# A change to a kernel

A Trainium2 kernel in raw Bass for eight cores. Each change is traced through the code before it is run; then its result is given, and at the end why.

## The inputs

From the reference program:

~~~python
D_MODEL = 1024
BATCH = 8
SEQ = 2048
DEPTH = 1
GRID_W = 64
CTX_LEN = 256
LRU_WIDTH = 1024
LRU_HEADS = 8
LRU_HEAD_DIM = LRU_WIDTH // LRU_HEADS
LRU_C = 8.0
CONV_WIDTH = 4
CONV_PAD_LEFT = 2
CONV_PAD_RIGHT = CONV_WIDTH - 1 - CONV_PAD_LEFT
FOURIER_WIDTH = 512
FOURIER_GROUPS = 4
FOURIER_GROUP_DIM = FOURIER_WIDTH // FOURIER_GROUPS
N_BRANCHES = 2
IN_COLS = 2 * LRU_WIDTH + FOURIER_WIDTH + N_BRANCHES * D_MODEL
D_FF = 4 * D_MODEL
N_MOD = 6
EPS = 1e-6
POS_MAX_PERIOD = 10000.0
def setup_inputs(seed: int = 0) -> dict:
    key = jax.random.key(seed)
    ks = jax.random.split(key, 24)
    f32 = jnp.float32
    nrm = lambda k, shape, fan_in: jax.random.normal(k, shape, f32) * (fan_in ** -0.5)
    u = jax.random.uniform(ks[12], (DEPTH, 2, LRU_WIDTH), f32, minval=0.9, maxval=0.999)
    s = u ** (1.0 / LRU_C)
    lam = jnp.log(s) - jnp.log1p(-s)
    return {
        "x": jax.random.normal(ks[0], (BATCH, SEQ, D_MODEL), f32),
        "c": jax.random.normal(ks[1], (BATCH, D_MODEL), f32),
        "ctx": jax.random.normal(ks[2], (BATCH, CTX_LEN, D_MODEL), f32),
        "c_ctx": jax.random.normal(ks[3], (D_MODEL,), f32),
        "w_mod": nrm(ks[4], (DEPTH, D_MODEL, N_MOD * D_MODEL), D_MODEL),
        "b_mod": 0.01 * jax.random.normal(ks[5], (DEPTH, N_MOD * D_MODEL), f32),
        "g_mix": 1.0 + 0.05 * jax.random.normal(ks[6], (DEPTH, D_MODEL), f32),
        "w_in": nrm(ks[7], (DEPTH, D_MODEL, IN_COLS), D_MODEL),
        "conv_w": nrm(ks[8], (DEPTH, CONV_WIDTH, LRU_WIDTH), CONV_WIDTH),
        "conv_b": 0.01 * jax.random.normal(ks[9], (DEPTH, LRU_WIDTH), f32),
        "w_a": nrm(ks[10], (DEPTH, 2, LRU_HEADS, LRU_HEAD_DIM, LRU_HEAD_DIM), LRU_HEAD_DIM),
        "b_a": 0.01 * jax.random.normal(ks[11], (DEPTH, 2, LRU_WIDTH), f32),
        "w_x": nrm(ks[13], (DEPTH, 2, LRU_HEADS, LRU_HEAD_DIM, LRU_HEAD_DIM), LRU_HEAD_DIM),
        "b_x": 0.01 * jax.random.normal(ks[14], (DEPTH, 2, LRU_WIDTH), f32),
        "lam": lam,
        "w_lru_out": nrm(ks[15], (DEPTH, LRU_WIDTH, D_MODEL), LRU_WIDTH),
        "w_f_out": nrm(ks[16], (DEPTH, FOURIER_WIDTH, D_MODEL), FOURIER_WIDTH),
        "w_out": nrm(ks[17], (DEPTH, D_MODEL, D_MODEL), D_MODEL),
        "g_mlp": 1.0 + 0.05 * jax.random.normal(ks[18], (DEPTH, D_MODEL), f32),
        "w1": nrm(ks[19], (DEPTH, D_MODEL, D_FF), D_MODEL),
        "w2": nrm(ks[20], (DEPTH, D_FF, D_MODEL), D_FF),
        "g_final": 1.0 + 0.05 * jax.random.normal(ks[21], (D_MODEL,), f32),
    }
~~~

## The kernel

This version passes the check below. Parts that the changes do not touch are left out, as marked.

~~~python
import math
import numpy as np
import ml_dtypes
from contextlib import ExitStack
import concourse.bass as bass
import concourse.mybir as mybir
from concourse.bass_utils import run_bass_kernel_spmd
F32 = mybir.dt.float32
BF16 = mybir.dt.bfloat16
AF = mybir.ActivationFunctionType
ALU = mybir.AluOpType
T = 2048
D = 1024
CT = 256
TL = CT + T
XL = TL + CT
EPS = 1e-6
NV = 176
GMOD1, GMOD1C, GMOD2, HGT1 = 0, 8, 16, 24
HBA, HBX, HCS, NQ, QQ, EPSC = 32, 48, 64, 80, 81, 82
V_C, V_CC, V_BM, V_GMIX, V_GMLP, V_CW, V_CB, V_BA, V_BX, V_LAM, V_GF = 0, 8, 16, 64, 72, 80, 112, 120, 136, 152, 168
XOFF = [0] + [CT + b * 512 for b in range(4)]
BLEN = [CT, 512, 512, 512, 512]
DOFF = [XOFF, [T] + [b * 512 for b in range(4)]]
BO = (2, 3, 0, 1)
SUMS = (0, 4, 8, 10, 12, 16)
# ... lines 27 to 35 stand in the diff
W1B = (0, 1, 4, 5)
W2B = (2, 3, 6)
FORD = tuple(range(8)) + tuple(range(16, 32)) + tuple(range(8, 16))
KB = 1024
def build_program():
    nc = bass.Bass("TRN2", target_bir_lowering=False)
    def din(name, shape, dt=F32):
        return nc.dram_tensor(name, shape, dt, kind="ExternalInput").ap()
    x_d = din("x", [4, 128, 8, 512])
    ctx_d = din("ctx", [128, 8, CT])
    pos_d = din("pos", [128, 384])
    vecs_d = din("vecs", [128, NV])
    wma_d = din("wma", [4, 128, 8, 512])
    wmb_d = din("wmb", [16, 128, 2, 8, 128])
    win_d = din("win", [20, 128, 8, 128])
    wg1_d = din("wg1", [4, 128, 2, 8, 128])
    wg2_d = din("wg2", [8, 128, 8, 128])
    wg_d = din("wg", [8, 128, 4, 128])
    wlru_d = din("wlru", [4, 128, 2, 8, 128])
    wfo_d = din("wfo", [8, 128, 4, 128])
    wout_d = din("wout", [2, 128, 4, 8, 128])
    w1_d = din("w1", [8, 128, 4, 8, 128])
    w2_d = din("w2", [8, 128, 32, 128])
    fc_d = din("fc", [128, 256], BF16)
    ct_d = din("ctab", [2, 128, 4, 512], BF16)
    st_d = din("stab", [2, 128, 4, 512], BF16)
    alt_d = din("alt", [128, 2], BF16)
    midrow_d = din("midrow", [1, 512], BF16)
    identf_d = din("identf", [128, 128], F32)
    out_d = nc.dram_tensor("out", [4, 128, 8, 512], F32, kind="ExternalOutput").ap()
    x1_d = nc.dram_tensor("x1_scr", [4, 128, 8, 512], F32, kind="Internal").ap()
    banks = [nc.alloc_psum_tensor("bank%d" % i, [128, 512], F32) for i in range(8)]
# ... lines 68 to 84 left out
    vecs = keep("vecs", [128, NV], F32)
# ... lines 86 to 138 left out
    for d in range(2):
        thr.append(at("thr%d" % d, [128, TL], F32, o))
        aa.append(at("aa%d" % d, [128, TL], F32, o + 4 * TL))
        o += 8 * TL
    mult = [at("mult%d" % d, [128, TL], BF16, o + d * 2 * TL) for d in range(2)]
    o += 4 * TL
    thi = [at("thi%d" % d, [128, TL], BF16, o + d * 2 * TL) for d in range(2)]
    o += 4 * TL
    xc1 = at("xc1", [128, XL], BF16, o)
    o += 2 * XL
    xc = [xc0, xc1]
# ... lines 150 to 208 left out
    pe_u, a_mir, v_fold, v_quad, v_umid = sem("pe_u"), sem("a_mir"), sem("v_fold"), sem("v_quad"), sem("v_umid")
    pe_z, a_z, v_z, pe_zm, a_zm = sem("pe_z"), sem("a_z"), sem("v_z"), sem("pe_zm"), sem("a_zm")
    pe_p, pe_q, pe_ny, a_p, a_ny, v_yf = sem("pe_p"), sem("pe_q"), sem("pe_ny"), sem("a_p"), sem("a_ny"), sem("v_yf")
    pe_f, v_f, p_dg = sem("pe_f"), sem("v_f"), sem("p_dg")
    pe_g, a_g, a_exp, a_sqg, a_mult = (
        sem("pe_g"), sem("a_g"), sem("a_exp"), sem("a_sqg"), sem("a_mult"))
    v_t1, v_bt, v_h, v_hs, v_yl = sem("v_t1"), sem("v_bt"), sem("v_h"), sem("v_hs"), sem("v_yl")
    pe_g2, a_g2, pe_fo, v_t2 = sem("pe_g2"), sem("a_g2"), sem("pe_fo"), sem("v_t2")
    pe_uy, a_uy, pe_mm, v_mm = sem("pe_uy"), sem("a_uy"), sem("pe_mm"), sem("v_mm")
    v_hv2 = sem("v_hv2")
    pe_g1, a_g1, pe_l, v_tm, v_mg = sem("pe_g1"), sem("a_g1"), sem("pe_l"), sem("v_tm"), sem("v_mg")
    p_xp, pe_o, v_x1, a_sq2, v_acc2 = sem("p_xp"), sem("pe_o"), sem("v_x1"), sem("a_sq2"), sem("v_acc2")
    pe_s2, a_rt2, a_rs2, v_xn2, a_h2 = sem("pe_s2"), sem("a_rt2"), sem("a_rs2"), sem("v_xn2"), sem("a_h2")
    pe_1, a_1, v_1 = sem("pe_1"), sem("a_1"), sem("v_1")
    pe_2, v_2, a_sq3, v_acc3 = sem("pe_2"), sem("v_2"), sem("a_sq3"), sem("v_acc3")
    pe_s3, a_rt3, a_rs3, v_fin = sem("pe_s3"), sem("a_rt3"), sem("a_rs3"), sem("v_fin")
    ring, place = [], {}
    def piece(kind, i, s, n):
        place[kind, i] = len(ring)
        ring.append((s, n))
    def piece4(kind, i, bs=range(4)):
        s = {"fo": v_t2, "g2": a_g2, "uy": a_uy}[kind]
        for b in bs:
            piece(kind, 4 * i + b, s, 4 * i + b + 1)
    def mods_before(h, j):
        return sum(sum(m) for m in MODS[:h]) + sum(MODS[h][:j])
    def piece_mod(h, j):
        if MODS[h][j]:
            piece("mod", mods_before(h, j), v_mm, mods_before(h, j) + 1)
    piece4("g2", 0)
    piece4("fo", 0)
    piece_mod(0, 2)
    for h in range(1, 8):
        piece4("uy", h - 1)
        if h == 7:
            piece4("uy", 7)
        piece_mod(h, 0)
        if h == 6:
            piece4("fo", 5)
        piece4("g2", h, range(2 if h == 7 else 0, 4))
        piece_mod(h, 1)
        if h != 5:
            piece4("fo", h)
        piece_mod(h, 2)
        if h == 6:
            piece4("g2", 7, range(2))
    assert mods_before(7, 2) == 16
    def g1_at(b, dc):
        return 8 * (dc // 4) + 4 * b + dc % 4 if b < 2 else 8 * b + dc
    def g1_bank(i):
        return banks[G1B[i % 6] if i < 16 else 4 + i % 2]
    def yv(h):
        return yt[:, :, h, :]
    def sp_prog(e):
        e.dma_start(out=vecs[:], in_=vecs_d).then_inc(d_vec, 16)
        e.dma_start(out=pos[:], in_=pos_d).then_inc(d_pos, 16)
        e.dma_start(out=identf[:], in_=identf_d).then_inc(d_id, 16)
        def load_x(n):
            for i in range(2):
                e.dma_start(out=xb[n][:, 4 * i:4 * i + 4, :], in_=x_d[BO[n]][:, 4 * i:4 * i + 4, :]).then_inc(d_x[n][i], 16)
        load_x(0)
        load_x(1)
        e.wait_ge(d_wf[1], 16)
        load_x(2)
        load_x(3)
        e.dma_start(out=xcb[:], in_=ctx_d).then_inc(d_ctx, 16)
        e.dma_start(out=fcm[:], in_=fc_d).then_inc(d_four, 16)
        e.dma_start(out=alt[:], in_=alt_d).then_inc(d_four, 16)
        e.dma_start(out=midrow[:], in_=midrow_d).then_inc(d_four, 16)
        e.wait_ge(a_h, AH1[3])
# ... lines 279 to 327 left out
    def pe_prog(e):
        def norm_sum(n, parts):
# ... lines 330 to 333 left out
            for q in parts:
                if 2 <= n < 4:
                    e.wait_ge(v_red, 2 * (n - 2) + q // 2 + 1)
                elif n == 4:
# ... lines 338 to 343 left out
        def in_four(n):
            for g in range(4):
# ... lines 346 to 349 left out
                elif n < 3:
                    e.wait_ge(a_mir, 4 * (n - 1) + g + 1)
                else:
                    e.wait_ge(v_fold, 2 * (g + 1))
                for k in range(8):
                    if g == 0 and n == 0:
                        e.wait_ge(v_hm, k + 1)
                    elif g == 0 and n >= 2 and k >= 6:
                        e.wait_ge(v_hm, 2 * n + k - 1)
                    elif g == 0:
# ... lines 360 to 366 left out
        def in_x(h, b):
# ... lines 368 to 370 left out
            if i >= 2:
                e.wait_ge(v_f, i - 1)
# ... lines 373 to 378 left out
            ins.then_inc(pe_f, 1)
        def conv(h, b):
# ... lines 381 to 384 left out
            e.wait_ge(v_f, max(10 * h + 5, i - 1))
            n = BLEN[b]
# ... lines 387 to 389 left out
            ins.then_inc(pe_f, 1)
        def chan_dft(n):
            g, j = n // 4, n % 4
            e.wait_ge(v_quad, 4 * (g + 1))
            if n >= 2:
                e.wait_ge(a_z if j % 2 == 0 else v_z, n // 2)
            bank = banks[6 + j % 2]
            for i in range(2):
                ts = slice((2 * j + i) * 128, (2 * j + i + 1) * 128)
                e.matmul(bank[:, i * 256:i * 256 + 128], lhsT=ue[g][:, ts], rhs=fcm[:, 0:128], start=True, stop=True)
                ins = e.matmul(bank[:, i * 256 + 128:i * 256 + 256], lhsT=uo[g][:, ts], rhs=fcm[:, 128:256],
                               start=True, stop=True)
            ins.then_inc(pe_z, 1)
        def seq_dft(n):
            g, par = n // 2, n % 2
            e.wait_ge(a_p, n) if n > 0 else e.wait_ge(a_z, 8)
            if n == 0:
                e.wait_ge(v_z, 8)
                e.wait_ge(d_tab[0], 16)
                e.wait_ge(d_tab[1], 16)
            for i in range(4):
                ins = e.matmul(banks[6][:], lhsT=Z[:, 4 * par + i, g, 0:128], rhs=ctab[:, par, i, :], start=i == 0,
                               stop=par == 1 and i == 3)
            if par == 0:
                e.wait_ge(a_zm, 1)
                ins = e.matmul(banks[6][:], lhsT=zmid[0:1, g * 128:(g + 1) * 128], rhs=midrow[0:1, :], start=False, stop=True)
            ins.then_inc(pe_p, 1)
            if n > 0:
                e.wait_ge(v_yf, 2 * n)
            for i in range(4):
                ins = e.matmul(banks[7][:], lhsT=Z[:, 4 * par + i, g, 128:256], rhs=stab[:, par, i, :], start=i == 0,
                               stop=i == 3)
            ins.then_inc(pe_q, 1)
        def seq_middle():
            e.wait_ge(a_p, 8)
            for g in range(4):
                for i in range(4):
                    e.matmul(banks[6][:, g:g + 1], lhsT=Z[:, i, g, 0:128], rhs=alt[:, 0:1], start=i == 0, stop=False)
                ins = e.matmul(banks[6][:, g:g + 1], lhsT=zmid[0:1, g * 128:(g + 1) * 128], rhs=midrow[0:1, 0:1],
                               start=False, stop=True)
            ins.then_inc(pe_ny, 1)
        def gates(h, d, b):
            p = 10 * h + 5 * d + b
            n = BLEN[b]
            if d == 0:
                e.wait_ge(v_f, 10 * h + 5 + b + 1)
                if b == 0:
                    e.wait_ge(d_wgt, 16 * (h + 1))
            for q in range(2):
                if p >= 2:
                    e.wait_ge(a_g, 2 * (p - 2) + q + 1)
                e.matmul(banks[2 * (p % 2) + q][:, 0:n], lhsT=wgt[:, 2 * q + d, :], rhs=xc[h % 2][:, XOFF[b]:XOFF[b] + n],
# ... lines 442 to 448 left out
        def gate2(dc, b):
            if b == 0:
                e.wait_ge(d_wg2, 16 * (dc + 1))
            bank = bank_for("g2", 4 * dc + b)
            for k in range(8):
                ins = e.matmul(bank[:], lhsT=wg2[:, k, :], rhs=hT[:, b, k, :], start=k == 0, stop=k == 7)
            ins.then_inc(pe_g2, 1)
        def four_out(dc, b):
            if b == 0:
                e.wait_ge(d_wfo, 16 * (dc + 1))
            bank = bank_for("fo", 4 * dc + b)
            for k in range(4):
                ins = e.matmul(bank[:], lhsT=wfo[:, k, :], rhs=yfT[:, k, b * 512:(b + 1) * 512], start=k == 0, stop=k == 3)
            ins.then_inc(pe_fo, 1)
        def in_y(h, b):
# ... lines 464 to 468 left out
            bank = bank_for("uy", 4 * h + b)
            for k in range(8):
                ins = e.matmul(bank[:], lhsT=w[:, k, :], rhs=hT[:, b, k, :], start=k == 0, stop=k == 7)
            ins.then_inc(pe_uy, 1)
        def mod_rest(h, j):
            if MODS[h][j] == 0:
                return
            i = mods_before(h, j)
            e.wait_ge(d_wmb, 16 * (i + 1))
            bank = bank_for("mod", i)
            for c in range(2):
                for k in range(8):
                    ins = e.matmul(bank[:, c:c + 1], lhsT=wmb[:, c, k, :], rhs=siluc[:, k:k + 1], start=k == 0, stop=k == 7)
            ins.then_inc(pe_mm, 1)
        def gate1(b, dcs):
            for dc in dcs:
                i = g1_at(b, dc)
                if b == 0 and dc % 2 == 0:
                    e.wait_ge(d_wg1[dc // 2], 16)
                if i >= 16:
                    e.wait_ge(a_g1, i - 1)
                elif i >= 6:
                    e.wait_ge(a_g1, i - 5)
                elif i == 2:
                    e.wait_ge(a_g, 160)
                elif i == 0:
                    e.wait_ge(v_f, 80)
                for k in range(8):
                    ins = e.matmul(g1_bank(i)[:], lhsT=wg1[dc // 4][:, dc % 4, k, :], rhs=hT[:, b, k, :], start=k == 0,
                                   stop=k == 7)
                ins.then_inc(pe_g1, 1)
# ... lines 500 to 534 left out
        def up(b, f):
# ... lines 536 to 541 left out
            elif i == 0:
# ... lines 543 to 549 left out
        def down(p, j):
# ... lines 551 to 556 left out
            elif i == 0:
# ... lines 558 to 565 left out
        def sum3(p):
            cs = PART[p]
            if p == 0:
                e.wait_ge(a_rt2, 4)
            else:
                e.wait_ge(a_rt3, p)
            e.wait_ge(v_acc3, 7 * (p + 1))
            e.matmul(banks[7][:, 0:cs.stop - cs.start], lhsT=ones[:], rhs=acc3[:, cs], start=True, stop=True).then_inc(pe_s3, 1)
        e.wait_ge(v_ones, 1)
        norm_sum(0, range(4))
        norm_sum(1, range(4))
        e.wait_ge(a_pre, 1)
        for b in range(4):
            e.wait_ge(d_wma[b], 16)
            for j in range(4):
                for k in range(8):
                    ins = e.matmul(banks[b][:, 2 * j:2 * j + 2], lhsT=wma[b][:, k, j * 128:(j + 1) * 128],
                                   rhs=siluc[:, k:16:8], start=k == 0, stop=k == 7)
            ins.then_inc(pe_mod, 1)
        in_four(0)
        in_x(0, 0)
        in_four(1)
        norm_sum(2, (2,))
        in_x(0, 1)
        in_four(2)
        in_x(0, 2)
        norm_sum(4, range(4))
        in_four(3)
        in_x(0, 3)
        in_x(0, 4)
        e.wait_ge(d_four, 48)
# ... lines 597 to 604 stand in the diff
                if h == 0:
                    in_x(1, b)
                    for n in ZX[b]:
                        chan_dft(n)
                elif b < 4:
                    in_y(h - 1, b)
            mod_rest(h, 0)
            if h == 0:
                e.wait_ge(v_umid, 4)
                e.wait_ge(v_z, 8)
                for q in range(4):
                    ins = e.matmul(banks[7][0:1, q * 128:(q + 1) * 128], lhsT=umid[:, q:q + 1], rhs=fcm[:, 0:128],
                                   start=True, stop=True)
                ins.then_inc(pe_zm, 1)
                for b in range(5):
                    conv(1, b)
                    if b % 2 == 1:
                        seq_dft(b // 2)
            elif h < 6:
                for b in range(5):
                    conv(h + 1, b)
            elif h == 6:
                for b in range(4):
                    four_out(5, b)
            for b in range(5):
                gates(h, 1, b)
                if b < 4:
                    if h == 0:
                        seq_dft(2 + b)
                    elif h < 7:
                        gate2(h, b)
                    else:
                        in_y(7, b)
            mod_rest(h, 1)
# ... lines 639 to 655 stand in the diff
                gate2(7, 3)
                gate1(0, (2, 3))
            if h != 5:
                for b in range(4):
                    four_out(h, b)
            mod_rest(h, 2)
            if h == 6:
                gate2(7, 0)
                gate2(7, 1)
        gate1(1, range(4))
        gate1(0, range(4, 8))
        gate1(1, range(4, 8))
        lru_out(0)
# ... lines 669 to 677 stand in the diff
        for b in range(4):
            for f in range(32):
                up(b, f)
                if f == 3:
                    if b == 0:
                        sum2(3)
                    else:
                        sum3(b - 1)
            for j in range(8):
                down(b, j)
        for j in range(8):
            down(4, j)
            if j == 1:
                sum3(3)
        sum3(4)
    def act_prog(e):
        def squares(n, q):
            src = xcb if n == 4 else xb[n]
            w = CT if n == 4 else 512
            if n == 4:
                e.wait_ge(d_ctx, 16)
            else:
                e.wait_ge(v_add, 2 * n + q // 2 + 1)
            if n == 4 and q >= 2:
                e.wait_ge(p_tree, q - 1)
            elif 4 * n + q >= 2:
                e.wait_ge(v_tree, 4 * n + q - 1)
            e.activation(out=sq[q % 2][:, :, 0:w], in_=src[:, 2 * q:2 * q + 2, :], func=AF.Square).then_inc(a_sq, 1)
        def root(n):
            w = CT if n == 4 else 512
            e.wait_ge(pe_sum, SUMS[n + 1])
            if n >= 2:
                e.wait_ge(v_xn, 5 * (n - 1))
            e.activation(out=rs[n % 2][:, 0:w], in_=banks[6 + n % 2][:, 0:w], func=AF.Ln, scale=1.0 / D,
                         bias=hv[:, EPSC:EPSC + 1]).then_inc(a_rt, 1)
            e.wait_ge(a_rt, n + 1)
            e.activation(out=rs[n % 2][:, 0:w], in_=rs[n % 2][:, 0:w], func=AF.Exp, scale=-0.5).then_inc(a_rs, 1)
        def modulate(n, ks):
            if n == 1:
                e.wait_ge(v_hv, 2)
            for k in ks:
                e.wait_ge(v_xn, 5 * n + XNK[k] + 1)
                if n == 4:
                    e.activation(out=hcT[:, k, :], in_=xcb[:, k, :], func=AF.Identity,
                                 scale=hv[:, GMOD1C + k:GMOD1C + k + 1], bias=modC[:, k:k + 1]).then_inc(a_h, 1)
                else:
                    e.activation(out=hT[:, BO[n], k, :], in_=xb[n][:, k, :], func=AF.Identity,
                                 scale=hv[:, GMOD1 + k:GMOD1 + k + 1], bias=modL[:, k:k + 1]).then_inc(a_h, 1)
        def mirror(n, g):
            i = 4 * n + g
            e.wait_ge(pe_u, i + 1)
            if n == 0:
                e.activation(out=mir[g][:, 1024:1025], in_=banks[i % 4][:, 0:1], func=AF.Identity)
            e.activation(out=mir[g][:, n * 512:(n + 1) * 512], in_=banks[i % 4][:], func=AF.Identity).then_inc(a_mir, 1)
        def x_out(b):
            e.wait_ge(pe_f, b + 1)
            if b == 0:
# ... lines 735 to 740 stand in the diff
            e.activation(out=Z[:, 2 * j:2 * j + 2, g, :], in_=banks[6][:].rearrange("p (a b) -> p a b", a=2),
                         func=AF.Identity).then_inc(a_z, 1)
        def gates(h, d, b):
            col = d * 8 + h
            if h > 0 and b == 0:
                e.wait_ge(v_bt, 2 * (h - 1) + d + 1)
            n = BLEN[b]
            do = DOFF[d][b]
            p = 10 * h + 5 * d + b
            e.wait_ge(pe_g, 2 * p + 1)
            e.activation(out=thr[d][:, do:do + n], in_=banks[2 * (p % 2)][:, 0:n], func=AF.Tanh, scale=0.5,
                         bias=hv[:, HBA + col:HBA + col + 1]).then_inc(a_g, 1)
            e.wait_ge(pe_g, 2 * p + 2)
            e.activation(out=thi[d][:, do:do + n], in_=banks[2 * (p % 2) + 1][:, 0:n], func=AF.Tanh, scale=0.5,
                         bias=hv[:, HBX + col:HBX + col + 1]).then_inc(a_g, 1)
        def decay(h, d):
            col = d * 8 + h
            if h > 0:
                e.wait_ge(v_h, 2 * (h - 1) + d + 1)
            e.wait_ge(a_g, 20 * h + 10 * d + 10)
            e.activation(out=aa[d][:], in_=thr[d][:], func=AF.Exp, scale=hv[:, HCS + col:HCS + col + 1],
                         bias=hv[:, HCS + col:HCS + col + 1]).then_inc(a_exp, 1)
        def square(h, d):
            e.wait_ge(a_exp, 2 * h + d + 1)
            e.activation(out=thr[d][:], in_=aa[d][:], func=AF.Square).then_inc(a_sqg, 1)
        def root_gate(h, d):
            e.wait_ge(a_sqg, 2 * h + d + 1)
            if h > 0:
                if d == 0:
                    e.wait_ge(v_hs, h)
                else:
                    e.wait_ge(v_yl, h)
            e.activation(out=mult[d][:], in_=thr[d][:], func=AF.Sqrt, scale=hv[:, NQ:NQ + 1],
                         bias=hv[:, QQ:QQ + 1]).then_inc(a_mult, 1)
        def gate2(dc, b):
            i = 4 * dc + b
            if dc > 0:
                e.wait_ge(v_t2, i - 3)
            e.wait_ge(pe_g2, i + 1)
            e.activation(out=g2b[:, b, :], in_=banks[6 + place["g2", i] % 2][:], func=AF.Tanh, scale=0.5).then_inc(a_g2, 1)
# ... lines 781 to 785 left out
        def gate1(b, dcs):
            for dc in dcs:
                i = g1_at(b, dc)
                if b >= 2:
                    e.wait_ge(v_tm, 8 * (b - 2) + dc + 1)
                elif b == 1 and dc == 0:
                    e.wait_ge(a_mult, 16)
                e.wait_ge(pe_g1, i + 1)
                e.activation(out=g1[b % 2][:, G1S[dc], :], in_=g1_bank(i)[:], func=AF.Tanh, scale=0.5).then_inc(a_g1, 1)
# ... lines 795 to 806 left out
        def norm2(b):
# ... lines 808 to 810 left out
            e.activation(out=rs2[:], in_=banks[6 + b % 2][:], func=AF.Ln, scale=1.0 / D,
                         bias=hv[:, EPSC:EPSC + 1]).then_inc(a_rt2, 1)
# ... lines 813 to 815 left out
        def modulate2(b, k):
            e.wait_ge(v_xn2, 8 * b + k + 1)
            e.activation(out=hT[:, b, k, :], in_=xn2[k % 2][:], func=AF.Identity, scale=hv[:, GMOD2 + k:GMOD2 + k + 1],
                         bias=modL[:, 24 + k:25 + k]).then_inc(a_h2, 1)
# ... lines 820 to 838 left out
        def root3(p):
            cs = PART[p]
            e.wait_ge(pe_s3, p + 1)
            e.activation(out=sq3[:, cs], in_=banks[7][:, 0:cs.stop - cs.start], func=AF.Ln, scale=1.0 / D,
                         bias=hv[:, EPSC:EPSC + 1]).then_inc(a_rt3, 1)
# ... lines 844 to 846 left out
        e.activation(out=siluc[:], in_=vecs[:, 0:16], func=AF.Silu).then_inc(a_pre, 1)
        e.activation(out=hv[:, HCS:HCS + 16], in_=vecs[:, V_LAM:V_LAM + 16], func=AF.Exp, scale=-1.0).then_inc(a_pre, 1)
        e.wait_ge(a_pre, 2)
        e.activation(out=hv[:, HCS:HCS + 16], in_=hv[:, HCS:HCS + 16], func=AF.Ln, bias=1.0).then_inc(a_pre, 1)
        e.wait_ge(v_pre, 1)
        for q in range(4):
            squares(0, q)
        root(0)
        for q in range(4):
            squares(1, q)
        root(1)
        modulate(1, range(8))
        for g in range(4):
            mirror(0, g)
        squares(2, 0)
        squares(2, 1)
        x_out(0)
        squares(2, 2)
        squares(2, 3)
        for g in range(4):
            mirror(1, g)
        root(2)
        squares(3, 0)
        squares(3, 1)
        modulate(2, range(6))
        squares(3, 2)
        squares(3, 3)
        x_out(1)
        for q in range(4):
            squares(4, q)
        root(3)
        modulate(3, range(6))
        root(4)
        x_out(2)
# ... lines 881 to 888 stand in the diff
            e.wait_ge(pe_p, n + 1)
            e.activation(out=psb[n % 2][:], in_=banks[6][:], func=AF.Identity).then_inc(a_p, 1)
        for h in range(8):
            for b in range(5):
# ... lines 893 to 900 stand in the diff
            if h < 7:
                decay(h, 0)
                if h == 0:
                    p_out(0)
                square(h, 0)
            if h == 0:
                p_out(1)
            for b in range(5):
                gates(h, 1, b)
                if b < 4 and h == 0:
                    p_out(2 + b)
                elif b < 4 and h < 7:
                    gate2(h, b)
                elif b < 4:
                    gelu(7, b)
            if h == 7:
                decay(7, 0)
                gate1(0, (0, 1))
                square(7, 0)
            decay(h, 1)
            if h == 0:
                p_out(6)
            if h == 7:
                gate2(7, 2)
                gate2(7, 3)
            square(h, 1)
            if h == 0:
                p_out(7)
                e.wait_ge(pe_ny, 1)
                e.activation(out=yfT[:, :, 1024:1025], in_=banks[6][:, 0:4].rearrange("p (a b) -> p a b", b=1),
                             func=AF.Identity).then_inc(a_ny, 1)
            if h == 7:
                gate1(0, (2, 3))
            root_gate(h, 0)
            root_gate(h, 1)
            if h == 6:
                gate2(7, 0)
                gate2(7, 1)
            if h == 0:
                e.wait_ge(v_yf, 16)
                for b in range(4):
                    gate2(0, b)
        gate1(1, range(4))
        gate1(0, range(4, 8))
        gate1(1, range(4, 8))
        gate1(2, range(8))
        for b in range(3):
            squares2(b)
            norm2(b)
            for k in range(8):
                modulate2(b, k)
# ... lines 952 to 958 stand in the diff
                relu(b, f)
                if b == 0 and f == 5:
                    norm2(3)
                if b == 0 and 6 <= f < 14:
                    modulate2(3, f - 6)
                if b > 0 and f == 5:
                    root3(b - 1)
            for j in range(8):
                square3(b, j)
        for j in range(8):
            square3(4, j)
            if j == 1:
                root3(3)
        root3(4)
    def rev(t):
        return bass.AP(t, TL - 1, [[TL, 128], [-1, TL]])
    def vec_prog(e):
        def add_pos(n, i):
            b = BO[n]
            e.wait_ge(d_pos, 16)
            e.wait_ge(d_x[n][i], 16)
            rows = bass.AP(pos, 8 * b, [[384, 128], [32, 4], [1, 8], [0, 64]])
            cols = bass.AP(pos, 128, [[384, 128], [64, 4], [0, 8], [1, 64]])
            v = xb[n][:, 4 * i:4 * i + 4, :].rearrange("p k (r c) -> p k r c", r=8)
            e.tensor_tensor(out=v, in0=v, in1=rows if i == 0 else cols, op=ALU.add).then_inc(v_add, 1)
        def tree(n, q):
            e.wait_ge(a_sq, 4 * n + q + 1)
            if n > 0 and q == 0:
                e.wait_ge(pe_sum, SUMS[n])
            e.tensor_tensor(out=red[q][:], in0=sq[q % 2][:, 0, :], in1=sq[q % 2][:, 1, :],
# ... lines 989 to 1012 left out
        def fold(n, g):
            b = BO[n]
            i = 4 * n + g
            bank = banks[i % 4]
# ... lines 1017 to 1021 left out
            first, mirrored = bank[:, 0:1], m[:, at0:at0 + 1]
# ... lines 1023 to 1029 left out
            e.tensor_tensor(out=(eh if b else el)[g][:], in0=bank[:], in1=back, op=ALU.add).then_inc(v_fold, 1)
            e.tensor_tensor(out=(oh if b else ol)[g][:], in0=bank[:], in1=back, op=ALU.subtract).then_inc(v_fold, 1)
        def quad(g):
            e.wait_ge(v_fold, 8 + 2 * (g + 1))
            cos_high = bass.AP(eh[g], 511, [[512, 128], [-1, 511]])
            sin_high = bass.AP(oh[g], 511, [[512, 128], [-1, 511]])
            e.tensor_tensor(out=ue[g][:, 1:512], in0=el[g][:, 1:512], in1=cos_high, op=ALU.add).then_inc(v_quad, 1)
            e.tensor_tensor(out=ue[g][:, 513:1024], in0=el[g][:, 1:512], in1=cos_high, op=ALU.subtract).then_inc(v_quad, 1)
            e.tensor_tensor(out=uo[g][:, 1:512], in0=ol[g][:, 1:512], in1=sin_high, op=ALU.subtract).then_inc(v_quad, 1)
            e.tensor_tensor(out=uo[g][:, 513:1024], in0=ol[g][:, 1:512], in1=sin_high, op=ALU.add).then_inc(v_quad, 1)
        def x_out(h, b):
            i = 10 * h + b
            e.wait_ge(pe_f, i + 1)
            dst = uxcp[:, 2:2 + CT] if b == 4 else uxp[:, 2 + BO[b] * 512:2 + (BO[b] + 1) * 512]
            e.tensor_copy(out=dst, in_=banks[4 + i % 2][:, 0:CT if b == 4 else 512]).then_inc(v_f, 1)
        def conv_out(h, b):
            i = 10 * h + 5 + b
            n = BLEN[b]
            cb = vecs[:, V_CB + h:V_CB + h + 1]
            bank = banks[4 + i % 2]
            e.wait_ge(pe_f, i + 1)
            ins = e.tensor_scalar(out=xc[h % 2][:, XOFF[b]:XOFF[b] + n], in0=bank[:, 0:n], scalar1=cb, scalar2=None,
                                  op0=ALU.add)
            if b == 0:
                ins = e.tensor_scalar(out=xc[h % 2][:, TL:TL + n], in0=bank[:, 0:n], scalar1=cb, scalar2=None, op0=ALU.add)
            ins.then_inc(v_f, 1)
        def z_out(n):
            g, j = n // 4, n % 4
            e.wait_ge(pe_z, n + 1)
            e.tensor_copy(out=Z[:, 2 * j:2 * j + 2, g, :],
                          in_=banks[7][:].rearrange("p (a b) -> p a b", a=2)).then_inc(v_z, 1)
        def y_four(n):
# ... lines 1062 to 1066 left out
            e.tensor_tensor(out=yfT[:, g, par:1024:2], in0=psb[n % 2][:], in1=banks[7][:], op=ALU.add).then_inc(v_yf, 1)
            j0 = 1 - par
            back = bass.AP(yfT, g * T + T - par - 2 * j0, [[4 * T, 128], [-2, 512 - j0]])
            e.tensor_tensor(out=back, in0=psb[n % 2][:, j0:512], in1=banks[7][:, j0:512], op=ALU.subtract).then_inc(v_yf, 1)
        def gate_x(h, d):
            e.wait_ge(a_g, 20 * h + 10 * d + 10)
            e.wait_ge(v_f, 10 * h + 10)
            e.scalar_tensor_tensor(out=thi[d][:], in0=thi[d][:], scalar=1.0,
                                   in1=xc[h % 2][:, 0:TL] if d == 0 else xc[h % 2][:, CT:XL],
# ... lines 1076 to 1090 left out
        def both(h):
            e.wait_ge(v_h, 2 * h + 2)
            e.tensor_tensor(out=mult[1][:, 0:T], in0=mult[0][:, CT:TL], in1=mult[1][:, 0:T], op=ALU.add).then_inc(v_hs, 1)
# ... lines 1094 to 1104 left out
        def mod_rest(h, j):
            if MODS[h][j] == 0:
                return
            i = mods_before(h, j)
            c0 = 16 + 2 * i
            e.wait_ge(pe_mm, i + 1)
            e.tensor_tensor(out=modL[:, c0:c0 + 2], in0=banks[6 + place["mod", i] % 2][:, 0:2],
                            in1=vecs[:, V_BM + c0:V_BM + c0 + 2], op=ALU.add).then_inc(v_mm, 1)
# ... lines 1113 to 1172 left out
        def final(p, js):
            cs = PART[p]
            e.wait_ge(a_rs3, p + 1)
            for j in js:
                xx = x2a[min(p, 3)] if j < 4 else x2b
                e.scalar_tensor_tensor(out=xx[:, j % 4, cs], in0=xx[:, j % 4, cs], scalar=vecs[:, V_GF + j:V_GF + j + 1],
# ... lines 1179 to 1184 left out
        e.tensor_scalar(out=hv[:, HBA:HBA + 16], in0=vecs[:, V_BA:V_BA + 16], scalar1=0.5, scalar2=None, op0=ALU.mult)
        e.tensor_scalar(out=hv[:, HBX:HBX + 16], in0=vecs[:, V_BX:V_BX + 16], scalar1=0.5, scalar2=None, op0=ALU.mult)
# ... lines 1187 to 1193 left out
        normalise(0)
        reduce(1)
        normalise(1)
        for b in range(4):
            vb = V_BM + 4 * b
            e.wait_ge(pe_mod, b + 1)
            e.tensor_tensor(out=modL[:, 4 * b:4 * b + 4], in0=banks[b][:, 0:8:2], in1=vecs[:, vb:vb + 4], op=ALU.add)
            e.tensor_tensor(out=modC[:, 4 * b:4 * b + 4], in0=banks[b][:, 1:8:2], in1=vecs[:, vb:vb + 4],
                            op=ALU.add).then_inc(v_mod, 1)
        e.wait_ge(v_mod, 4)
        e.scalar_tensor_tensor(out=hv[:, GMOD1:GMOD1 + 8], in0=modL[:, 8:16], scalar=1.0, in1=vecs[:, V_GMIX:V_GMIX + 8],
                               op0=ALU.add, op1=ALU.mult).then_inc(v_hv, 1)
        e.scalar_tensor_tensor(out=hv[:, GMOD1C:GMOD1C + 8], in0=modC[:, 8:16], scalar=1.0,
                               in1=vecs[:, V_GMIX:V_GMIX + 8], op0=ALU.add, op1=ALU.mult).then_inc(v_hv, 1)
        modulate(0, range(8))
        add_pos(2, 0)
        add_pos(2, 1)
        reduce(2)
        add_pos(3, 0)
        add_pos(3, 1)
        normalise(2)
        modulate(2, (6, 7))
        reduce(3)
        fold(2, 0)
        fold(2, 1)
        normalise(3)
        modulate(3, (6, 7))
        fold(2, 2)
        fold(2, 3)
        normalise(4)
# ... lines 1224 to 1241 stand in the diff
        for h in range(8):
            if h > 1:
                scan(h - 1, 0)
            mod_rest(h, 0)
            if h < 6:
                for b in range(5):
                    conv_out(h + 1, b)
                    if h == 0 and b % 2 == 1:
                        y_four(b // 2)
            if h == 6:
                for b in range(4):
                    four_out(5, b)
            if h > 0:
                scan(h - 1, 1)
                both(h - 1)
                y_lru(h - 1)
            gate_x(h, 0)
            if h == 0:
                for n in range(2, 6):
                    y_four(n)
            mod_rest(h, 1)
            for b in range(2):
                if h < 6:
                    x_out(h + 2, b)
                if h == 6:
                    conv_out(7, b)
            if h == 0:
                y_four(6)
            gate_x(h, 1)
# ... lines 1271 to 1277 stand in the diff
            if h == 0:
                scale_x(0, 0)
                scale_x(0, 1)
                scan(0, 0)
            if h != 5:
                for b in range(4):
                    four_out(h, b)
            mod_rest(h, 2)
            if h > 0:
                scale_x(h, 0)
                if h == 7:
                    scan(7, 0)
                scale_x(h, 1)
        scan(7, 1)
        both(7)
        y_lru(7)
        e.wait_ge(v_mm, 16)
        e.scalar_tensor_tensor(out=hv[:, GMOD2:GMOD2 + 8], in0=modL[:, 32:40], scalar=1.0, in1=vecs[:, V_GMLP:V_GMLP + 8],
                               op0=ALU.add, op1=ALU.mult)
        e.tensor_scalar(out=hv[:, HGT1:HGT1 + 8], in0=modL[:, 16:24], scalar1=0.5, scalar2=None,
                        op0=ALU.mult).then_inc(v_hv2, 1)
        e.wait_ge(v_hv2, 1)
        for b in range(4):
            merge(b)
            if b > 0:
                for k in range(5, 8):
                    normalise2(b - 1, k)
            residual(b)
        for b in range(4):
            for f in range(32):
# ... lines 1308 to 1319 left out
    def pool_prog(e):
# ... lines 1321 to 1332 left out
        def load_x(h):
            if h > 0:
                e.wait_ge(pe_f, 10 * (h - 1) + 5)
# ... lines 1336 to 1352 left out
        def diag(h):
# ... lines 1354 to 1356 left out
            else:
                e.wait_ge(pe_f, 10 * h)
            for k in range(4):
                e.tensor_scalar(out=dg[:, k, :], in0=identf[:], scalar1=vecs[:, V_CW + k * 8 + h:V_CW + k * 8 + h + 1],
# ... lines 1361 to 1383 left out
        diag(1)
        load_x(2)
        for h in range(8):
            if h == 7:
                e.wait_ge(pe_f, 80)
                e.dma_start(out=wg1[0][:, 0:2, :, :], in_=wg1_d[0]).then_inc(d_wg1[0], 16)
                e.wait_ge(v_t1, 14)
                e.dma_start(out=wg1[0][:, 2:4, :, :], in_=wg1_d[1]).then_inc(d_wg1[1], 16)
            elif h > 0:
                load_y(h)
                if MODS[h][0]:
                    load_mod(mods_before(h, 1))
            if h < 6:
                diag(h + 2)
            if h == 6:
                load_fo(6)
            if h < 7:
                load_gates(h + 1)
            if 0 < h < 7:
                load_g2(h + 1)
            if MODS[h][1]:
                load_mod(mods_before(h, 2))
            if h < 5:
                load_x(h + 3)
            if h == 5:
                e.wait_ge(pe_f, 75)
                e.dma_start(out=wx[:], in_=win_d[15]).then_inc(d_wx, 16)
            if h == 0:
                e.wait_ge(pe_ny, 1)
                load_y(0)
# ... lines 1414 to 1420 stand in the diff
            e.dma_start(out=wg1[1][:, 2 * i:2 * i + 2, :, :], in_=wg1_d[2 + i]).then_inc(d_wg1[2 + i], 16)
        e.wait_ge(v_t2, 32)
        e.wait_ge(pe_uy, 32)
        for i in range(4):
            e.dma_start(out=wlru[i // 2][:, 2 * (i % 2):2 * (i % 2) + 2, :, :], in_=wlru_d[i]).then_inc(d_wlru[i], 16)
        e.wait_ge(v_h, 15)
        e.wait_ge(a_mult, 16)
        for i in range(2):
            e.dma_start(out=wout[:, 4 * i:4 * i + 4, :, :], in_=wout_d[i]).then_inc(d_wout[i], 16)
        e.wait_ge(d_pos2, 16)
        def load_up(b):
            for i in range(2):
                e.dma_start(out=w1[:, 8 * b + 4 * i:8 * b + 4 * i + 4, :, :], in_=w1_d[2 * b + i]).then_inc(d_w1[2 * b + i], 16)
        for b in range(4):
            e.wait_ge(d_xp[b], 32)
            add_pos(xp[b], b)
            if b == 3:
                e.wait_ge(d_x1s[1], 32)
                e.wait_ge(v_xn2, 16)
                load_up(0)
                e.wait_ge(v_mg, 24)
                load_up(2)
        e.wait_ge(v_mg, 32)
        load_up(3)
        for j in range(8):
            if j == 2:
                e.wait_ge(pe_o, 32)
                e.wait_ge(v_xn2, 32)
                e.wait_ge(d_x1s[2], 32)
                e.wait_ge(d_x1s[3], 32)
                load_up(1)
# ... lines 1452 to 1502 left out
def kernel(x, c, ctx, c_ctx, w_mod, b_mod, g_mix, w_in, conv_w, conv_b, w_a, b_a, w_x, b_x,
# ... lines 1504 to 1535 left out
    for b in range(B):
# ... lines 1537 to 1539 left out
        m["vecs"] = np.ascontiguousarray(np.concatenate([_fm(c[b])] + common_cols, axis=1))
        assert m["vecs"].shape == (128, NV)
# ... lines 1542 to 1549 left out
~~~

## The check

Each version is built for the chip and then run in the instruction-level simulator with its race detector on. The run must end, and the outputs must be finite and agree with the reference within bounds. A version can fail by a data race, a semaphore race, a deadlock, NaN or inf, wrong values, a read of memory that it has not written, or a refusal by the build. The simulator fills memory that was never written with NaN and refuses most reads of bytes that still belong to an earlier tile.

## Change 1, to the kernel above

~~~diff
--- before.py
+++ after.py
@@ -27,9 +27,8 @@
 AH1 = (0, 0, 8, 14, 20)
 XN = (0, 1, 2, 4, 6, 8)
 XNK = (0, 1, 2, 2, 3, 3, 4, 4)
-ZC = ((0,), (1,), (2, 3), (4, 5), (6, 7))
-ZX = ((8, 9), (10, 11), (12, 13), (14, 15), ())
-MODS = ((0, 0, 1), (1, 1, 1), (1, 1, 1), (1, 1, 1), (1, 1, 1), (1, 1, 1), (0, 0, 0), (0, 0, 0))
+ZX = ((0, 1, 2), (3, 4, 5), (6, 7, 8, 9), (10, 11, 12), (13, 14, 15))
+MODS = ((0, 0, 1), (1, 1, 1), (1, 1, 0), (1, 1, 0), (1, 1, 0), (1, 1, 0), (1, 1, 1), (1, 0, 0))
 G1S = (4, 5, 6, 7, 0, 1, 2, 3)
 G1B = (4, 5, 0, 1, 2, 3)
 PART = (slice(0, 512), slice(0, 512), slice(0, 512), slice(0, 256), slice(256, 512))
@@ -597,8 +596,7 @@
         e.wait_ge(a_rt, 5)
         for b in range(5):
             conv(0, b)
-            for n in ZC[b]:
-                chan_dft(n)
+        e.wait_ge(v_fold, 16)
         for h in range(8):
             for b in range(5):
                 gates(h, 0, b)
@@ -639,17 +637,20 @@
             if h < 6:
                 for b in range(5):
                     in_x(h + 2, b)
-                    if h == 0 and b % 2 == 1:
-                        seq_dft(6 + b // 2)
+                    if h == 0 and 1 <= b < 3:
+                        seq_dft(5 + b)
+                    if h == 0 and b == 2:
+                        seq_middle()
+                        e.wait_ge(a_ny, 1)
+                        e.wait_ge(v_yf, 16)
+                        gate2(0, 0)
+                        gate2(0, 1)
             if h == 6:
                 for b in range(5):
                     conv(7, b)
             if h == 0:
-                seq_middle()
-                e.wait_ge(a_ny, 1)
-                e.wait_ge(v_yf, 16)
-                for b in range(4):
-                    gate2(0, b)
+                gate2(0, 2)
+                gate2(0, 3)
             if h == 7:
                 gate1(0, (0, 1))
                 gate2(7, 2)
@@ -669,9 +670,10 @@
         gate1(2, range(8))
         out_proj(0)
         lru_out(1)
-        gate1(3, range(8))
+        gate1(3, range(4))
         out_proj(1)
         lru_out(2)
+        gate1(3, range(4, 8))
         out_proj(2)
         lru_out(3)
         out_proj(3)
@@ -735,6 +737,16 @@
                 e.wait_ge(p_zero, 4)
             dst = uxcp[:, 2:2 + CT] if b == 4 else uxp[:, 2 + BO[b] * 512:2 + (BO[b] + 1) * 512]
             e.activation(out=dst, in_=banks[4 + b % 2][:, 0:CT if b == 4 else 512], func=AF.Identity).then_inc(v_f, 1)
+        def conv_out(h, b):
+            i = 10 * h + 5 + b
+            n = BLEN[b]
+            cb = vecs[:, V_CB + h:V_CB + h + 1]
+            bank = banks[4 + i % 2]
+            e.wait_ge(pe_f, i + 1)
+            ins = e.activation(out=xc[h % 2][:, XOFF[b]:XOFF[b] + n], in_=bank[:, 0:n], func=AF.Identity, bias=cb)
+            if b == 0:
+                ins = e.activation(out=xc[h % 2][:, TL:TL + n], in_=bank[:, 0:n], func=AF.Identity, bias=cb)
+            ins.then_inc(v_f, 1)
         def z_out(n):
             g, j = n // 4, n % 4
             e.wait_ge(pe_z, n + 1)
@@ -881,8 +893,8 @@
         modulate(4, range(8))
         x_out(3)
         x_out(4)
-        for n in range(0, 8, 2):
-            z_out(n)
+        for b in range(5):
+            conv_out(0, b)
         def p_out(n):
             if n >= 2:
                 e.wait_ge(v_yf, 2 * (n - 1))
@@ -893,8 +905,10 @@
                 gates(h, 0, b)
                 if h > 0 and b < 4:
                     gelu(h - 1, b)
-                elif b < 4:
-                    z_out(ZX[b][0])
+                elif h == 0:
+                    for n in ZX[b]:
+                        if n % 2 == 0:
+                            z_out(n)
             if h == 0:
                 e.wait_ge(pe_zm, 1)
                 e.activation(out=zmid[:], in_=banks[7][0:1, :], func=AF.Identity).then_inc(a_zm, 1)
@@ -952,7 +966,9 @@
                 if b == 0 and k >= 5:
                     gate1(3, (k - 5,))
             if b == 0:
-                gate1(3, range(3, 8))
+                gate1(3, (3,))
+            if b == 1:
+                gate1(3, range(4, 8))
         squares2(3)
         for b in range(4):
             for f in range(32):
@@ -1224,18 +1240,13 @@
         for g in range(4):
             fold(3, g)
         quad(0)
+        quad(1)
         for b in range(5):
-            conv_out(0, b)
-            if b == 1:
-                quad(1)
-            for n in ZC[b]:
-                if n % 2 == 1:
-                    z_out(n)
-        quad(2)
-        for b in range(5):
+            if b == 0:
+                e.wait_ge(v_f, 10)
             x_out(1, b)
-            if b == 1:
-                quad(3)
+            if b < 2:
+                quad(2 + b)
             for n in ZX[b]:
                 if n % 2 == 1:
                     z_out(n)
@@ -1271,7 +1282,7 @@
             for b in range(2, 5):
                 if h < 6:
                     x_out(h + 2, b)
-                if h == 0 and b == 3:
+                if h == 0 and b == 2:
                     y_four(7)
                 if h == 6:
                     conv_out(7, b)
@@ -1414,7 +1425,7 @@
                 load_g2(1)
             if h < 7 and h != 5:
                 load_fo(h + 1)
-            if MODS[h][2] and mods_before(h + 1, 0) < 16:
+            if MODS[h][2]:
                 load_mod(mods_before(h + 1, 0))
         e.wait_ge(pe_fo, 32)
         for i in range(2):
~~~

### Trace

1. Hunks in order.
 - `ZC` goes, `ZX` carries all 16 `chan_dft` indices, and `MODS` is redistributed.
 - PE: no `chan_dft` inside conv(0); `wait_ge(v_fold, 16)` is added.
 - PE h=0: `seq_dft(6)`, `seq_dft(7)`, `seq_middle` and `gate2(0,0..1)` move into the `in_x(2,b)` loop (banks 4 to 7; `a_ny`, `v_yf`).
 - PE: `gate1(3)` is split around `out_proj(1)` and `lru_out(2)`.
 - ACT: a new `conv_out` (banks 4/5, `xc[0]`, `v_f`); even `z_out` calls follow `ZX`; `gate1(3)` is split.
 - Vector: conv_out(0) is removed, `wait_ge(v_f, 10)` added, `quad` reordered, `y_four(7)` at b==2.
 - Pool: the `< 16` guard on `load_mod` is dropped.

2. ACT `conv_out(0,b)`. `i = 5+b`, bank `4 + i % 2`, wait `pe_f >= i+1`. PE `conv` waits `v_f >= max(5, i-1)`. conv(0,0) has i=5, bank 5, and needs 5, which is all of ACT's x_out(0). conv(0,2) has i=7, bank 5, and needs 6, which is conv_out(0,0). conv(0,4) has i=9, bank 5, and needs 8, which is conv_out(0,2) (i=7, bank 5). `in_x(1,0)` has i=10, bank 4, and needs 9, which is conv_out(0,3) (i=8, bank 4). For b=0 two activations precede one increment; the Trainium skill's PSUM page gives ScalarE a strict FIFO, and the increment rides on the second. A PSUM source, a bf16 SBUF output and a `[128,1]` bias are legal for ACTIVATE. `vecs` was already used by ACT's first instruction.

3. Can `v_f` be met by mixed increments? ACT brings it from 0 to 10, and vector's first increment is in x_out(1,0), after `e.wait_ge(v_f, 10)`. The two engines' increments are therefore ordered. `gate_x` waits `v_f >= 10h+10`, so it sees ACT's `xc[0]`. x_out(1,0) overwrites `uxp` only after `pe_f >= 11`, behind all of conv(0).

4. `gates(0,0,b)` writes banks 0 to 3, which `fold` reads (`banks[i % 4]`). The removed `chan_dft` used to imply the folds through `v_quad`. Folds n=2 and n=3 each give 4 groups times 2 increments, 16 in all, so the new `wait_ge(v_fold, 16)` covers the last of them.

5. `ZX` trips.
 - b=0: PE runs 0 and 1 on banks 6 and 7, then 2 needs `a_z >= 1`; ACT does gates(0,0,0), then z_out(0).
 - b=1: 3 needs `v_z >= 1`; vector does x_out(1,0), quad(2), z_out(1). 4 needs `v_quad >= 8` from the early quad(1) and `a_z >= 2` from z_out(2). 5 needs z_out(3), which follows quad(3).
 - b=2: 6 needs z4, 7 needs z5, 8 needs `v_quad >= 12` and z6, and 9 needs z7. ACT's gates(0,0,2) precedes z6, and PE has already issued those gates.
 - b=4: 13 needs z11, 14 needs z12, 15 needs z13.
 Eight even and eight odd evacuations make `a_z = v_z = 8`, as seq_dft(0) asks. No cycle appears. Bank 6 is free at the start by `e.wait_ge(a_rt, 5)`.

6. Buffers: `thr`, `thi` and `xc0` are now written earlier relative to `quad` and `chan_dft`. The addresses of `xc0` and the fold buffers are in left-out lines, so an overlap cannot be judged.

7. h=0 tail. in_x(2,1), seq_dft(6), in_x(2,2), seq_dft(7). The last waits `a_p >= 7` and `v_yf >= 14`, given by p_out(6) and y_four(6); vector reaches y_four(6) after x_out(2,1). `seq_middle` waits `a_p >= 8`, from p_out(7). `v_yf >= 16` needs y_four(7), now after x_out(2,2), whose `pe_f >= 23` comes from the in_x(2,2) already issued; leaving y_four(7) at b==3 would have blocked here. gate2(0,0) and gate2(0,1) are ring entries 0 and 1; gate2(0,2) needs `a_g2 >= 1`, and ACT's gate2(0,0) waits only for `v_yf >= 16` and `pe_g2`. It proceeds.

8. `MODS` totals. 1 + 3 + 2·4 + 3 + 1 = 16, so `assert mods_before(7, 2) == 16` holds. Pool loads: h=0 loads 1; h=1 loads 2, 3, 4; h=2 loads 5, 6; on to h=6, which loads 13, 14 and finally `mods_before(7,0) = 15`. No index 16 is asked for, so the dropped guard is harmless. Vector's mod_rest(7,0) waits `pe_mm >= 16`.

9. Does the ring order still match PE's order? `ring` holds (release semaphore, value) for each piece, and `place` fixes the bank as `6 + place % 2`, as vector's `mod_rest` and ACT's `gate2` show. At h=1: uy(0), mod(1,0), g2(1), mod(1,1), fo(1), mod(1,2); PE issues that sequence. At h=6: uy(5), mod(6,0), fo(5), g2(6), mod(6,1), fo(6), mod(6,2), g2(7,0..1); PE runs in_y(5), mod_rest(6,0), four_out(5), gate2(6), mod_rest(6,1), four_out(6), mod_rest(6,2), gate2(7,0..1). These match.

10. h=7 is new ground: the old row was (0,0,0), now it is (1,0,0). The ring code runs
 `piece4("uy", h - 1)`, `if h == 7: piece4("uy", 7)`, `piece_mod(h, 0)`,
 so it lists uy 24..27, uy 28..31, mod 15. PE runs `in_y(h - 1, b)` in the d=0 loop, then `mod_rest(h, 0)`, and only in the following `gates(h, 1, b)` loop `in_y(7, b)`. PE's order is therefore uy 24..27, mod 15, uy 28..31. The orders differ.

11. Consequence. With k = place of mod 15, the entries at k-4..k-1 are uy 28, 29, 30, 31. With two alternating banks, piece k reuses the bank of piece k-2, which is uy 30, stored as `(a_uy, 31)`. The body of `bank_for` is left out, but a two-bank ring of (semaphore, value) pairs serves exactly this wait: before mod 15, `wait_ge(a_uy, 31)`. That count needs ACT's gelu(7,2) to evacuate in_y(7,2), which stands later on the PE queue than mod_rest(7,0). PE blocks, `pe_uy` stays at 28 and `a_uy` at 28 at most. ACT then stalls in `gates(7, 1, ...)` on `pe_g`, vector in mod_rest(7,0) on `pe_mm >= 16`, and Pool at `wait_ge(pe_uy, 32)` at the latest. Nothing else raises `a_uy`. Were there no such wait, mod 15 would instead share a bank with an unevacuated uy piece.

12. `gate1(3)` split: PE issues dc 0..3, out_proj(1), lru_out(2), then 4..7. ACT handles dc 0..2 at k=5..7 of b=0, then 3, then 4..7 after b=1. The `a_g1 >= i-1` waits follow that order. The remaining banks are in left-out lines, and this stage comes after h=7.

13. Weighing: the conv_out move, the ZX schedule and the h=0 tail all hold on the printed waits. The mod piece at h=7 sits in the ring behind uy(7) while PE issues it ahead. That closes a cycle on every schedule and is met before the gate1 split. The forecast is a hang, with PE waiting at mod_rest(7,0). The remaining doubt is the unseen body of `bank_for` and the unseen addresses.

Verdict before the run: it deadlocks (chance of passing: 4 in 100).

### Result

The version deadlocked.

~~~text
DeadlockException: Deadlock detected!
simulate(): machine quiescent with 5 timeline(s) still parked — deadlock:
  Core 0: PE waits for ACT, ACT waits for PE.
  Core 0: PE is stuck at I-2740 (EventSemaphore, just before kernel.py:480): a_uy (Sem226) is 28 and must be >= 31. ACT I-7225 (Activation, kernel.py:796) would add 1, but comes 5 instructions after I-7220, where ACT is stuck; 3 more instructions would add to it.
  Core 0: ACT is stuck at I-7220 (EventSemaphore, just before kernel.py:763): pe_g (Sem211) is 150 and must be >= 151. PE I-2758 (Matmult, kernel.py:440) would add 1, but comes 18 instructions after I-2740, where PE is stuck; 9 more instructions would add to it.
  Core 0: DVE is stuck at I-8591 (EventSemaphore, just before kernel.py:1127): pe_mm (Sem227) is 15 and must be >= 16. PE I-2756 (Matmult, kernel.py:480) would add 1, but comes 16 instructions after I-2740, where PE is stuck.
  Core 0: SP is stuck at I-188 (EventSemaphore, just before kernel.py:288): v_yl (Sem220) is 6 and must be >= 8. DVE I-8599 (TensorTensor, kernel.py:1113) would add 1, but comes 8 instructions after I-8591, where DVE is stuck; 1 more instruction would add to it.
  Core 0: PL is stuck at I-9739 (EventSemaphore, just before kernel.py:1432): pe_fo (Sem223) is 28 and must be >= 32. PE I-2873 (Matmult, kernel.py:460) would add 1, but comes 133 instructions after I-2740, where PE is stuck; 3 more instructions would add to it.
~~~

## Trying a fix

Steps 10 and 11 found this fault. PE waits at I-2740 for `a_uy` 31 while it is 28: mod 15 sits in `ring` behind uy 28 to 31. `mod_rest(7, 0)` precedes `in_y(7, b)`, so `piece_mod(h, 0)` must precede `piece4("uy", 7)`.

~~~diff
--- before.py
+++ after.py
@@ -240,7 +240,7 @@
     for h in range(1, 8):
         piece4("uy", h - 1)
+        piece_mod(h, 0)
         if h == 7:
             piece4("uy", 7)
-        piece_mod(h, 0)
         if h == 6:
             piece4("fo", 5)
~~~

Mod 15 then needs only uy 26, `a_uy` 27, which is already reached, and uy 29 needs `v_mm` 16, which DVE gives without uy 29. Other rows keep their order, and `place` moves the readers' banks too. Risks: the later load of `wmb` against `wg1` in unseen placements, and the split `gate1(3)`, where ACT takes dc 4 only after `norm2(1)`; if PE's second sum came later than that split, it would deadlock. Passing is more likely. Chance of passing: 73 in 100.

The patched version passed the check.

The patched version passed, so neither risk in the forecast came true in the simulator; it was not run on a chip. The patch cures the fault: it only puts `ring` in PE's issue order and gives up no overlap and no part of the change. The forecast's two-back waits rest on the left-out body of `bank_for`, and its doubts on unseen placements and sums. No run tested the split of `gate1(3)` alone.

## Why change 1 failed

The ring derives each piece's bank-release wait from its place in the list, so the list has to follow PE's issue order; otherwise a piece can wait for the evacuation of one that PE issues after it. The rule comes from the code; `bank_for` is not printed, and the message confirms its wait. The old row `(0, 0, 0)` made `piece_mod(7, 0)` and `mod_rest(7, 0)` do nothing. In-order engine queues with unsatisfiable semaphore waits would hang a chip too (not run there).

The trace in hindsight. The forecast of a deadlock was right, and steps 10 and 11 decided it; both hold.

One detail of step 1 is false. `seq_dft(6)` and `seq_dft(7)` do not move into the `in_x(2, b)` loop: the removed lines show both already there, at b = 1 and b = 3. `seq_dft(6)` stays at b = 1, `seq_dft(7)` comes forward to b = 2, and only `seq_middle` and the first two `gate2` calls, with their waits, move in. Step 7 states the new order correctly, so the forecast does not rest on the slip.

Step 11 rested on the left-out body of `bank_for`; the message bears out that its wait is the ring pair of the piece two places earlier. Step 6 (addresses) and step 12 (remaining banks) rested on left-out lines. The patched version differs from the failing one only in the ring order and passed, which settles both for the simulator.

To carry over. When a change enables, adds or moves a piece in a kernel that derives bank-release waits from a separately written list, compare that list's order with the engine's issue order at each place touched. A table entry that goes from zero to nonzero enables such a piece.
